# A change to a kernel

A Trainium2 kernel in raw Bass. Each change is traced through the code before it is run; then its result is given, and at the end why.

## The inputs

From the reference program:

~~~python
D_MODEL = 2048
BATCH = 1
SEQ = 256
DEPTH = 2
N_MIXERS = 2
HEAD_DIM = 128
N_QK_HEADS = D_MODEL // HEAD_DIM
N_V_HEADS = 2 * N_QK_HEADS
QK_DIM = N_QK_HEADS * HEAD_DIM
V_DIM = N_V_HEADS * HEAD_DIM
GDN_CONV_DIM = 2 * QK_DIM + V_DIM
GDN_PROJ_DIM = GDN_CONV_DIM + V_DIM + 4 * N_V_HEADS
SHORT_CONV_WIDTH = 5
CHUNK = 64
CONF_WIDTH = 31
FFN_HIDDEN = (8 * D_MODEL + 3 * 256 - 1) // (3 * 256) * 256
N_GDN_LAYERS = (DEPTH + 1) // 2
N_CONF_LAYERS = DEPTH // 2
RMS_EPS = 1e-6
LN_EPS = 1e-5
L2_EPS = 1e-6
kernel_name = "hybrid_gdn_conformer_encoder"
_drawn_inputs = setup_inputs
def setup_inputs(seed: int = 0) -> dict:
    key = jax.random.key(seed)
    ks = iter(jax.random.split(key, 32))
    f32 = jnp.float32
    nrm = lambda shape, s: jax.random.normal(next(ks), shape, f32) * s
    D = D_MODEL
    dt = jnp.exp(jax.random.uniform(next(ks), (N_GDN_LAYERS, 2, N_V_HEADS), f32,
                                    float(np.log(1e-3)), float(np.log(1e-1))))
    return {
        "x": nrm((BATCH, SEQ, D), 1.0),
        "c": nrm((BATCH, D), 1.0),
        "ada_w": nrm((DEPTH, D, 6 * D), 0.5 * D ** -0.5),
        "ada_b": nrm((DEPTH, 6 * D), 0.02),
        "norm_w": 1.0 + nrm((DEPTH, 4, D), 0.1),
        "gdn_in_w": nrm((N_GDN_LAYERS, D, GDN_PROJ_DIM), D ** -0.5),
        "gdn_conv_w": nrm((N_GDN_LAYERS, SHORT_CONV_WIDTH, GDN_CONV_DIM), SHORT_CONV_WIDTH ** -0.5),
        "gdn_A_log": jnp.log(jax.random.uniform(next(ks), (N_GDN_LAYERS, 2, N_V_HEADS), f32, 1.0, 16.0)),
        "gdn_dt_bias": dt + jnp.log(-jnp.expm1(-dt)),
        "gdn_norm_w": 1.0 + nrm((N_GDN_LAYERS, HEAD_DIM), 0.1),
        "gdn_out_w": nrm((N_GDN_LAYERS, V_DIM, D), V_DIM ** -0.5),
        "cf_pw1_w": nrm((N_CONF_LAYERS, D, 2 * D), D ** -0.5),
        "cf_pw1_b": nrm((N_CONF_LAYERS, 2 * D), 0.02),
        "cf_dw_w": nrm((N_CONF_LAYERS, CONF_WIDTH, D), CONF_WIDTH ** -0.5),
        "cf_dw_b": nrm((N_CONF_LAYERS, D), 0.02),
        "cf_ln_w": 1.0 + nrm((N_CONF_LAYERS, D), 0.1),
        "cf_ln_b": nrm((N_CONF_LAYERS, D), 0.02),
        "cf_pw2_w": nrm((N_CONF_LAYERS, D, D), D ** -0.5),
        "cf_pw2_b": nrm((N_CONF_LAYERS, D), 0.02),
        "ffn_in_w": nrm((DEPTH, D, 2 * FFN_HIDDEN), D ** -0.5),
        "ffn_out_w": nrm((DEPTH, FFN_HIDDEN, D), FFN_HIDDEN ** -0.5),
    }
def setup_inputs(seed=0):
    import zlib
    import numpy as np
    out = dict(_drawn_inputs(seed))
    spreads = {}
    factors = {'cf_pw1_b': 5.313, 'cf_dw_b': 3.037, 'cf_ln_b': 5.366, 'cf_pw2_b': 3.136}
    for name, (base, spread) in spreads.items():
        noise = np.random.default_rng([zlib.crc32(name.encode()), seed]).standard_normal(out[name].shape)
        drawn = base * np.exp(spread * noise) if base else spread * noise
        out[name] = __import__('jax').numpy.asarray(drawn.astype(out[name].dtype))
    for name, factor in factors.items():
        out[name] = (out[name] * factor).astype(out[name].dtype)
    return out
~~~

## The kernel

This version passes the check below. Parts that the changes do not touch are left out, as marked.

~~~python
import concourse.bass as bass
from concourse import mybir
from contextlib import ExitStack, contextmanager
P = 128
D = 2048
T = 256
TT = T // P
KC = D // P
NSL = 512
KT = 4
TILE = KT * NSL
HQ, HV = 16, 32
QKV = 2 * HQ * P + HV * P
NQKV = QKV // NSL
VD = HV * P
# ... lines 16 to 19 left out
HID = 5632
# ... lines 21 to 25 left out
    def __init__(self, sem, n=0):
        self.sem, self.n, self.off = sem, n, 0
# ... lines 28 to 42 left out
def build(nc, x_in, c_in, ada_w, ada_b, norm_w, gdn_in_w, gdn_conv_w, gdn_A_log, gdn_dt_bias,
          gdn_norm_w, gdn_out_w, cf_pw1_w, cf_pw1_b, cf_dw_w, cf_dw_b, cf_ln_w, cf_ln_b,
# ... lines 45 to 50 left out
    MUL, ADD, SUB, MIN = ALU.mult, ALU.add, ALU.subtract, ALU.min
    I32 = mybir.dt.int32
    G_QKV = 0
    G_Z = G_QKV + 4 * NQKV
# ... lines 55 to 67 left out
    with stack:
        def sb(name, shape, dt=F32, at=stack):
            return at.enter_context(nc.sbuf_tensor(name, shape, dt))
        def sem(name):
            return stack.enter_context(nc.semaphore(name))
# ... lines 73 to 75 left out
        d_v = dram("d_v", (TT, P, VD))
        d_z = dram("d_z", (TT, P, VD))
# ... lines 78 to 87 left out
        ones = sb("ones", [P, P])
        NV_NORM, NV_ADAB, NV_C, NV_CONV, NV_DW, NV_CF = 0, 128, 320, 336, 656, 1152
        vec = sb("vec", [P, 1232])
        V_PW1B, V_DWB, V_LNW, V_LNB = NV_CF, NV_CF + 32, NV_CF + 48, NV_CF + 64
        cond = sb("cond", [P, KC])
        mod = sb("mod", [P, 12, KC])
        aff = sb("aff", [P, 4, KC])
        cwc = sb("cwc", [P, 4, KC])
# ... lines 96 to 98 left out
        alog = sb("alog", [P, 2, 64])
# ... lines 100 to 102 left out
        aring = sb("aring", [P, 2, D], at=ada_st)
        aacc = sb("aacc", [P, 2, D], at=ada_st)
# ... lines 105 to 118 left out
        gwb = sb("gwb", [P, 4, P], at=p1)
# ... lines 120 to 122 left out
        aring0 = sb("aring0", [P, 4, D], at=p0)
        p0.close()
        h_hi = sb("h_hi", [P, KC, T], F32R, at=p1)
        h_lo = sb("h_lo", [P, KC, T], F32R, at=p1)
# ... lines 127 to 142 left out
        wba = ev[:, :, :, :].rearrange("p a t n -> p (a t n)")
        baT = ba[:, :, :].rearrange("p t c -> p (t c)")
        crow = kst[0:KC, 0, 0:P]
# ... lines 146 to 188 left out
        h_hi3 = sb("h_hi3", [P, KC, T], F32R, at=p3)
        h_lo3 = sb("h_lo3", [P, KC, T], F32R, at=p3)
# ... lines 191 to 211 left out
        pst = stack.enter_context(nc.psum_tensor("pst", [P, 4, T], F32))
        psn = stack.enter_context(nc.psum_tensor("psn", [P, 4, T], F32))
# ... lines 214 to 218 left out
        ps_o = psn[:, 0:2, :].rearrange("p a (b m) -> p (a b) m", m=P)
        ps_oT = psn[:, 2:4, :]
        w_land = [sem(f"w_land{i}") for i in range(4)]
        w_hi = sem("w_hi")
        w_lo = sem("w_lo")
        w_used = sem("w_used")
        ps_read = sem("ps_read")
        a_land = [sem(f"a_land{i}") for i in range(2)]
        a0_land = [sem(f"a0_land{i}") for i in range(4)]
        a_used = sem("a_used")
        a_fin = sem("a_fin")
        mod_ok = sem("mod_ok")
        init = sem("init")
# ... lines 232 to 238 stand in the diff
        vec_ok = sem("vec_ok")
        cond_ok = sem("cond_ok")
        sq_ok = sem("sq_ok")
        ms_ok = sem("ms_ok")
        rt_ok = sem("rt_ok")
        rs_ok = sem("rs_ok")
        xn_ok = sem("xn_ok")
        pre_tr = sem("pre_tr")
        hf_v, hf_s = sem("hf_v"), sem("hf_s")
        pre_hi = sem("pre_hi")
        pre_lo = sem("pre_lo")
        aff_ok = sem("aff_ok")
        x_up = sem("x_up")
# ... lines 252 to 276 left out
        gw_land = sem("gw_land")
        c_land, skk_land = sem("c_land"), sem("skk_land")
# ... lines 279 to 319 left out
        def invert(count, js):
            work = sinv[:, :]
            for j in js:
# ... lines 323 to 330 left out
                count.inc(nc.vector.tensor_tensor(to, to, tmp, ADD))
        def rows4(w, r0, n0):
            return w[ds(r0, KT * P), ds(n0, NSL)].rearrange("(j p) n -> p j n", p=P)
        def tile4(ap):
            return ap.rearrange("p (j n) -> p j n", n=NSL)
        gdn_in, gdn_out = gdn_in_w[0], gdn_out_w[0]
        pw1, pw2 = cf_pw1_w[0], cf_pw2_w[0]
        @block.sync
        def _(sp):
            def load_w(g, slot, src, dst=None, unsplit=0, raw=False):
                if raw:
                    sp.wait_ge(w_used, g - 3)
                elif not isinstance(g, int) or g >= 4:
                    sp.wait_ge(w_lo, g - 3 - unsplit)
                sp.dma_start(tile4(wraw[:, slot, :]) if dst is None else dst, src).then_inc(w_land[slot], 16)
            def load_ada(a, ring, flat, k):
                layer, part = flat
                slot = load_ada.slot
                load_ada.slot = 1 - slot
                if not isinstance(a, int) or a >= 2:
                    sp.wait_ge(a_used, a - 1)
                sp.dma_start(ring[:, slot, :], ada_w[layer][ds(k * P, P), ds(part * D, D)]).then_inc(a_land[slot], 16)
            load_ada.slot = 0
            def load_ada0(a):
                if a >= 4:
                    sp.wait_ge(a_used, a - 3)
                sp.dma_start(aring0[:, a % 4, :], ada_w[0][a % KC * P:(a % KC + 1) * P, a // KC * D:(a // KC + 1) * D]
                             ).then_inc(a0_land[a % 4], 16)
# ... lines 359 to 362 left out
            for r0, src in ((0, norm_w.rearrange("l n (k p) -> (l n k) p", p=P)),
                            (1, ada_b[0:1].rearrange("a (k p) -> (a k) p", p=P)),
                            (2, ada_b[1:2].rearrange("a (k p) -> (a k) p", p=P))):
                sp.dma_start(stage[0:src.shape[0], r0, :], src).then_inc(vec_land, 16)
            conv_rows = gdn_conv_w[0].rearrange("k (b p) -> (k b) p", p=P)
            for n in range(3):
                r = min(P, conv_rows.shape[0] - n * P)
                sp.dma_start(stage[0:r, 4 + n, :], conv_rows[n * P:n * P + r, :]).then_inc(vec_land, 16)
            dw_rows = cf_dw_w[0].rearrange("k (b p) -> (k b) p", p=P)
            for n in range(4):
                r = min(P, dw_rows.shape[0] - n * P)
                sp.dma_start(stage[0:r, 7 + n, :], dw_rows[n * P:n * P + r, :]).then_inc(vec_land, 16)
            r0 = 0
            for src in (cf_pw1_b, cf_dw_b, cf_ln_w, cf_ln_b):
                s = src.rearrange("a (k p) -> (a k) p", p=P)
                sp.dma_start(stage[r0:r0 + s.shape[0], 11, :], s).then_inc(vec_land, 16)
                r0 += s.shape[0]
# ... lines 380 to 399 stand in the diff
                    load_qkv(2 * i + s + 2)
            inv_view = d_inv.rearrange("(h t q) s i j -> h t q i s j", t=TT, q=4)
            def load_qk(h):
                sp.dma_start(qk[:, 0, :], d_qkn[ds(HQ + h, 1)].rearrange("a p t -> p (a t)")).then_inc(qk_land, 16)
                sp.dma_start(qk[:, 1, :], d_qkn[ds(h, 1)].rearrange("a p t -> p (a t)")).then_inc(qk_land, 16)
            def load_rr(h):
                sp.dma_start(rr[:, :, :].rearrange('p c t -> p (c t)'), d_rr[ds(h, 1)].rearrange("a c t -> (a c t)").partition_broadcast(P)).then_inc(rr_land, 16)
            def load_v(h):
                sp.dma_start(vt[:, :, :, :].rearrange("p t a m -> p t (a m)"),
                             d_v[:, :, ds(2 * P * h, 2 * P)].rearrange("t p n -> p t n")).then_inc(v_land, 16)
            def load_z(h):
                sp.dma_start(zt[:, :, :, :].rearrange("p t a m -> p t (a m)"),
                             d_z[:, :, ds(2 * P * h, 2 * P)].rearrange("t p n -> p t n")).then_inc(z_land, 16)
# ... lines 413 to 434 left out
            def store_inv():
                sp.wait_ge(c_v, C_INV)
                for part, to in ((slice(0, 16), inv_out0), (slice(16, P), inv_out)):
                    for (s0, s1), src in (((2, 6), sinv[:, :]), ((6, 8), sdec[:, 0:2]), ((0, 2), sdec[:, 2:4])):
                        sp.dma_start(d_inv[part, s0:s1].rearrange("p s i j -> p (s i j)"),
                                     src[part].rearrange("p s i j -> p (s i j)")).then_inc(to, 16)
            for z in range(NZ):
                for j in range(4):
                    load_w(G_Z + 4 * z + j, (G_Z + j) % 4, rows4(gdn_in, j * KT * P, QKV + z * NSL))
# ... lines 444 to 450 left out
            load_w(G_GO, G_GO % 4, rows4(gdn_out, 0, 0))
# ... lines 452 to 466 left out
            def load_ada2(m):
                load_ada(48 + m, aring2, (0, 3 + m // KC), m % KC)
            for j in range(1, 8):
                load_w(G_GO + j, (G_GO + j) % 4, rows4(gdn_out, j * KT * P, 0))
# ... lines 471 to 475 left out
            for n in range(1, 4):
                for j in range(8):
                    load_w(G_GO + 8 * n + j, (G_GO + j) % 4, rows4(gdn_out, j * KT * P, n * NSL))
                    load_ada2(8 * n + j)
            def load_ffn(layer, g0):
                skip = 32 * layer
                w_in, w_out, a0 = ffn_in_w[layer], ffn_out_w[layer], (80, 176)[layer]
                for j in range(8):
                    if j == 4:
                        sp.wait_ge(x_up, 2 + 4 * layer)
                        load_ada(a0, aring3, (layer, 5), 0)
                        load_ada(a0 + 1, aring3, (layer, 5), 1)
                    load_w(g0 + j, (g0 + j) % 4, rows4(w_in, (j % 4) * KT * P, (j // 4) * HID), unsplit=skip)
                    if j >= 4:
                        load_ada(a0 + j - 2, aring3, (layer, 5), j - 2)
                with sp.Fori(0, (GRP - 1) // 2) as i:
                    at = 0
                    for s in range(2):
                        n = 2 * i + s + 1
                        for j in range(12):
                            if j < 4:
                                src = rows4(w_in, j * KT * P, n * NSL)
                            elif j < 8:
                                src = rows4(w_out, (n - 1) * NSL, (j - 4) * NSL)
                            else:
                                src = rows4(w_in, (j - 8) * KT * P, HID + n * NSL)
                            load_w(g0 + 8 + 24 * i + 12 * s + j, (g0 + j) % 4, src, unsplit=skip)
                            if layer and j == 6:
                                load_ada(a0 + 6 + 2 * i + s, aring3, (1, 5), 6 + 2 * i + s)
                            if layer == 0 and j in ADA_AT:
                                flat, k = ((1, i), at) if at < 16 else ((0, 5), 6 + 2 * i + at - 16)
                                load_ada(86 + 18 * i + at, aring3, flat, k)
                                at += 1
                for j in range(4):
                    g = g0 + 8 + 12 * (GRP - 1) + j
                    load_w(g, g % 4, rows4(w_out, (GRP - 1) * NSL, j * NSL), unsplit=skip)
            load_ffn(0, G_F0)
            for i in range(4):
                for j in range(8):
                    load_w(G_P1 + 8 * i + j, (G_P1 + j) % 4, rows4(pw1, (j % 4) * KT * P, i * NSL + (j // 4) * D),
                           raw=8 * i + j >= 4)
            for j in range(4):
                load_w(G_P2 + j, (G_P2 + j) % 4, rows4(pw2, j * KT * P, 0), raw=True)
            sp.wait_ge(t_g, 4)
            sp.wait_ge(t_a, 4)
            sp.dma_start(pw2b, cf_pw2_b[0].partition_broadcast(P)).then_inc(pb_land, 16)
            with sp.Fori(1, 4) as n:
                for j in range(4):
                    load_w(G_P2 + 4 * n + j, (G_P2 + j) % 4, rows4(pw2, j * KT * P, n * NSL), unsplit=32)
# ... lines 525 to 530 left out
        def _(pe):
            mm = nc.tensor.matmul
            def tr(dst, src):
                return nc.tensor.transpose(dst, src, ident[:, :])
            unsplit = [0]
            def tile32(g, slot, ps, a, kcs, first, last, ready):
                pe.wait_ge(w_land[slot], 4 * (g - slot) + 16)
                pe.wait_ge(*ready)
                for j, kc in enumerate(kcs):
                    for t in range(TT):
                        i = mm(ps[:, t, :], a[:, kc, t * P:(t + 1) * P], wraw[:, slot, j * NSL:(j + 1) * NSL],
                               start=first and j == 0, stop=last and j == len(kcs) - 1)
                i.then_inc(w_used, 1)
            def tile(g, slot, ps, a_hi, a_lo, kcs, first, last, width=NSL, ready=None):
# ... lines 545 to 547 left out
                for j, kc in enumerate(kcs):
                    wh = whi[:, slot, j * width:(j + 1) * width]
                    for n, a in enumerate((a_hi, a_lo)):
                        for t in range(TT):
                            mm(ps[:, t, 0:width], a[:, kc, t * P:(t + 1) * P], wh,
                               start=first and j + n == 0, stop=False)
                pe.wait_ge(w_lo, g + 1 - unsplit[0])
                for j, kc in enumerate(kcs):
                    wl = wlo[:, slot, j * width:(j + 1) * width]
                    for t in range(TT):
                        i = mm(ps[:, t, 0:width], a_hi[:, kc, t * P:(t + 1) * P], wl, start=False,
                               stop=last and j == len(kcs) - 1)
                i.then_inc(w_used, 1)
            def pre(n, src):
                for q in range(4):
# ... lines 563 to 566 left out
                    ps = (pst, psn)[q % 2]
                    for j in range(4):
                        for t in range(TT):
                            i = tr(ps[:, j, t * P:(t + 1) * P], src[:, t, (4 * q + j) * P:(4 * q + j + 1) * P])
                    i.then_inc(pre_tr, 1)
            def fin(a_end, acc):
                pe.wait_ge(a_used, a_end)
                for kc in range(KC):
                    i = mm(psn[:, 0, kc:kc + 1], acc[:, kc * P:(kc + 1) * P], ones[:, 0:1], start=True, stop=True)
                i.then_inc(a_fin, 1)
            pe.wait_ge(init, 2)
            pe.wait_ge(crow_land, 16)
            nc.tensor.transpose(psn[:, 3, 0:KC], crow, ident[0:KC, 0:KC]).then_inc(crow_tr, 1)
# ... lines 580 to 586 left out
            i.then_inc(vec_tr, 1)
            pe.wait_ge(xn_ok, TT)
            pe.wait_ge(cond_ok, 1)
            for q in range(4):
                if q >= 2:
                    pe.wait_ge(xt_ok, q - 1)
                for j in range(4):
                    for t in range(TT):
                        i = tr((pst, psn)[q % 2][:, j, t * P:(t + 1) * P], y1[:, t, (4 * q + j) * P:(4 * q + j + 1) * P])
                i.then_inc(pre_tr, 1)
            pe.wait_ge(xt_ok, 4)
            fin(KC, aacc[:, 0, :])
            pe.wait_ge(mod_ok, 1)
# ... lines 600 to 612 stand in the diff
                for kc in range(KC):
                    if kc % 4 == 0:
                        pe.wait_ge((hf_v, hf_s)[kc // 4 % 2], kc // 8 + 1)
                    i = mm(psn[:, 0, :], wba[:, kc * P:(kc + 1) * P], xT[:, kc, :], start=kc == 0, stop=kc == KC - 1)
                i.then_inc(ba_done, 1)
            def gate_turn():
                pe.wait_ge(ba_T, 1)
                for t in range(TT):
                    i = tr(psn[:, 1, t * P:(t + 1) * P], baT[:, t * P:(t + 1) * P])
                i.then_inc(ba_tr, 1)
            def qkv_slice(s, par, lag1, lag2, after={}):
                S = S_QKV + s
                for j in range(4):
                    if j == 0 and (not isinstance(S, int) or S >= 2):
                        pe.wait_ge(ps_read, S - 1)
                    tile(G_QKV + 4 * s + j, (G_QKV + j) % 2, psg[:, (1 + par) % 2], h_hi, h_lo,
# ... lines 629 to 633 left out
            def lags(s, par, j, lag1, lag2):
# ... lines 635 to 642 left out
                if j == 1 and lag2 == "n":
# ... lines 644 to 646 left out
                    for b in range(2):
                        i = mm(psn[:, 2 * b:2 * b + 2, :], ones[:, :], sq[:, 2 * b:2 * b + 2, :], start=True, stop=True)
                    i.then_inc(nrm_done, 1)
                if j == 1 and lag2 == "v":
# ... lines 651 to 654 left out
                    vps = psn[:, :, :].rearrange("p (t a) b -> p t (a b)", t=TT)
# ... lines 656 to 659 left out
            def gate_sums():
                pe.wait_ge(c_init, C_TRI)
                pe.wait_ge(c_v, C_G)
                incl = psn[:, 0, 0:P].rearrange("p (t c) -> p t c", t=TT)
                cross = psn[:, 0, P:2 * P].rearrange("p (t c) -> p t c", t=TT)
                for d in range(2):
                    g = bt[:, 2, :, 64 + 32 * d:96 + 32 * d]
                    mm(incl[:, :, 32 * d:32 * d + 32], tri[:, 2 * d, :], g, start=True, stop=True)
                    i = mm(cross[:, :, 32 * d:32 * d + 32], tri[:, 2 * d + 1, :], g, start=True, stop=True)
                i.then_inc(c_p, 1)
            def gate_rows():
                pe.wait_ge(c_v, C_ROWT)
                for t in range(TT):
                    i = tr(psn[:, 2, t * P:(t + 1) * P], rowsT[:, t, :])
                i.then_inc(c_p, 1)
            def kk(n):
                pe.wait_ge(kst_land, 16 * (n + 1))
                pe.wait_ge(vb_ev, n + 1)
                for b in range(4):
                    for t in range(TT):
                        k = kst[:, b, t * P:(t + 1) * P]
                        i = mm(psn[:, b, t * P:(t + 1) * P], k, k, start=True, stop=True)
# ... lines 682 to 694 left out
            def z_slice(z, par, lag1=False, lag2=None, first=False):
                S = S_Z + z
                pe.wait_ge(ps_read, S - 1)
                for j in range(4):
# ... lines 699 to 701 left out
                    if first and j == 1:
                        pe.wait_ge(qk_land, 32)
                        pe.wait_ge(conv_done, NQKV)
                        for jt in range(2):
                            i = mm(pst[:, 2 * jt:2 * jt + 2, :], qk[:, 0, jt * P:(jt + 1) * P],
# ... lines 707 to 711 left out
            fin(48, aacc[:, 0, :])
            for z in range(2, NZ):
                z_slice(z, z % 2, first=z == NZ - 1)
            def step(h):
# ... lines 716 to 718 left out
                def u_stage(o):
                    for c in range(4):
                        t = o if c < 2 else 1 - o
                        i = mm(ps_a[:, c, :], t64[:, q, c, t, :], rv[:, q, o, c, :], start=True, stop=True)
                    i.then_inc(u_done, 1)
                def w_stage(d):
                    pe.wait_ge(lm_done, 2 * h + d + 1)
                    for c in (2 * d, 2 * d + 1):
                        for t in range(TT):
                            i = mm(ps_w[:, 2 * c + t, :], lm[:, c, t, :], inv[:, slot_of(0, c), t, :], start=True, stop=True)
                    i.then_inc(w_done, 1)
                def t_stage(d):
                    pe.wait_ge(wt_done, 2 * h + d + 1)
                    for c in (2 * d, 2 * d + 1):
                        for t in range(TT):
                            i = mm(ps_w[:, 2 * c + t, :], wt[:, c, t, :], inv[:, slot_of(1, c), t, :], start=True, stop=True)
# ... lines 735 to 739 left out
                if M:
# ... lines 741 to 744 left out
                    for jt in range(2):
                        i = mm(psg[:, 0, jt, :], qk[:, 0, jt * P:(jt + 1) * P],
# ... lines 747 to 752 left out
                if B:
                    pe.wait_ge(uc_done, 2 * b + 1)
                    for c in range(4):
                        i = mm(ps_b[:, c, :], dec[:, q, c, 0, 1, :], uu[:, 0, c, :], start=True, stop=True)
# ... lines 757 to 763 left out
                if A:
                    for c in range(4):
                        f = first(c // 2)
                        for t in range(TT):
                            i = mm(ps_n[f, c % 2, t, :], inv[f, slot_of(1, c), t, f], wt[f, c, t, f], start=True, stop=True)
                    i.then_inc(tn_done, 1)
                if B:
# ... lines 771 to 773 left out
                    for t in range(TT):
                        for v in range(2):
# ... lines 776 to 783 left out
                            for n, (seg, c, o) in enumerate(terms):
                                i = mm(ps_o[:, 2 * t + v, :], dec[:, q, c, 1, seg, :], uu[:, o, c, :],
# ... lines 786 to 794 left out
                if A:
                    pe.wait_ge(tn_ok, 2 * (h + 1))
                    for c in range(4):
                        f, s = first(c // 2), second(c // 2)
                        for t in range(TT):
                            i = mm(ps_y[s, c % 2, t, :], dec[f, par, c, 0, 2 * t, s], tnb[f, c % 2, t, :], start=True, stop=True)
# ... lines 801 to 803 left out
                    for c in range(4):
                        f, s = first(c // 2), second(c // 2)
                        for t in range(TT):
                            i = mm(ps_n[f, c % 2, t, :], yb2[s, c % 2, t, :], t64[s, par, c, t, s], start=True, stop=True)
# ... lines 808 to 818 left out
            pe.wait_ge(mod_ok, 4)
            fin(80, aacc2)
            def ffn(f, g0, s0, n_pre):
                def sl(S, par, g, kcs_tiles, a_hi, a_lo, ready=None, after=None):
                    pe.wait_ge(ps_read, S - 1)
                    for j, kcs in enumerate(kcs_tiles):
# ... lines 825 to 842 left out
                with pe.Fori(0, (GRP - 1) // 2) as i:
                    for s in range(2):
# ... lines 845 to 848 left out
                        def last(j):
                            if f == 0 and s == 1 and j == 2:
                                pe.wait_ge(mod_ok, 5 + i)
                                fin(102 + 18 * i, aacc3[:, 1, :])
                        sl(S + 5, (1, 0), g + 8, whole, h_hi3, h_lo3, after=last)
                turn(GRP - 1)
                pe.wait_ge(mod_ok, 10 + f)
# ... lines 856 to 860 left out
            def turn2(ready, src, dst, done, free):
# ... lines 862 to 864 left out
                for b in range(4):
                    for t in range(TT):
                        i = tr(dst[:, b, t * P:(t + 1) * P], src[:, t, b * P:(b + 1) * P])
                i.then_inc(done, 1)
            def pw1_pair(n, lag):
                for j in range(8):
# ... lines 871 to 875 left out
                    if j == 0 and lag:
                        turn2((ps_read, S_P1 + 2 * n), ev4[:, 1], psn, t_g, (sg_ok, n - 1))
# ... lines 878 to 882 left out
            turn2((ps_read, S_P2), ev4[:, 1], psn, t_g, (sg_ok, 3))
            unsplit[0] = 32
            pe.wait_ge(dw_ok, 3)
            for kc in range(12):
                i = mm(psg[:, 0, 0, 0:T], ones[:, :], dwo[:, kc, :], start=kc == 0, stop=kc == 11)
# ... lines 888 to 891 left out
            for m, k in enumerate(TAPS_V):
                off = k - CTAPS // 2
                a, e = max(0, -off), T - max(0, off)
                for b in range(2):
                    i = mm(psn[:, 2 * b, a:e], diag[:, b, m, :], glu[:, 2 + b, a + off:e + off], start=m == 0, stop=m == CTAPS - 1)
            i.then_inc(dwp_done, 1)
            def square_sums(q):
                pe.wait_ge(ln_s, q + 1)
                for j in range(4):
                    i = mm(psg[:, 1, 1, 0:T], ones[:, :], lnsq[:, q, j * T:(j + 1) * T], start=q + j == 0, stop=q + j == 6)
# ... lines 902 to 905 left out
            for j in range(4):
                i = mm(psg[:, 1, 0, 0:T], ones[:, :], dwo[:, 12 + j, :], start=j == 0, stop=j == 3)
# ... lines 908 to 919 left out
        def _(dve):
            tt, ts, stt = nc.vector.tensor_tensor, nc.vector.tensor_scalar, nc.vector.scalar_tensor_tensor
            unsplit = [0]
            def lo(g, j):
                dve.wait_ge(w_hi, g + 1 - unsplit[0])
                tt(wlo[:, j % 2, :], wraw[:, j % 4, :], whi[:, j % 2, :].bitcast(F32), SUB).then_inc(w_lo, 1)
            def ada(a, par, ring, acc, k, first=False):
                dve.wait_ge(a_land[par], 8 * (a - 2 * KC - par) + 16)
                c = cond[:, ds(k, 1)]
                if first:
                    ts(acc, ring[:, par, :], c, None, MUL).then_inc(a_used, 1)
                else:
                    dve.wait_ge(a_used, a)
                    stt(acc, ring[:, par, :], c, acc, MUL, ADD).then_inc(a_used, 1)
            def mod_add(n, flat):
                dve.wait_ge(a_fin, n)
                tt(mod[:, ds(flat, 1), :].rearrange("p a k -> p (a k)"), psn[:, 0, 0:KC],
                   vec[:, ds(NV_ADAB + flat * KC, KC)], ADD).then_inc(mod_ok, 1)
            def pre(n, xn, hi, lo_, hfb, mods, low0, weights=None):
                dve.wait_ge(mod_ok, mods)
                stt(aff[:, n, :], mod[:, 3 * n + 1, :], 1.0, vec[:, NV_NORM + 2 * n * KC:NV_NORM + (2 * n + 1) * KC],
                    ADD, MUL).then_inc(aff_ok, 1)
                for t in range(TT):
                    dve.wait_ge(sq_ok, TT * n + t + 1)
                    r = st[:, 2 * n, t:t + 1]
                    ts(r, r, 1.0 / D, RMS_EPS, MUL, ADD).then_inc(ms_ok, 1)
# ... lines 946 to 950 left out
                if hi is None:
                    for q in (0, 2):
                        dve.wait_ge(pre_tr, 4 * n + q + 1)
                        for j in range(4):
                            kc = 4 * q + j
                            i = ts(hfb[:, kc, :], pst[:, j, :], aff[:, n, kc:kc + 1], mod[:, 3 * n, kc:kc + 1], MUL, ADD)
                        i.then_inc(hf_v, 1)
                    return
                def low(q):
                    dve.wait_ge((hf_v, hf_s)[q % 2], 2 * n + q // 2 + 1)
                    dve.wait_ge(pre_hi, (0, 4, 8, 8)[n] + q + 1)
                    tt(lo_[:, 4 * q:4 * q + 4, :], hfb[:, q % 2], hi[:, 4 * q:4 * q + 4, :].bitcast(F32),
                       SUB).then_inc(pre_lo, 1)
                for q in (0, 2):
# ... lines 965 to 967 left out
                    for j in range(4):
                        kc = 4 * q + j
                        i = ts(hfb[:, 0, j, :], pst[:, j, :], aff[:, n, kc:kc + 1], mod[:, 3 * n, kc:kc + 1], MUL, ADD)
# ... lines 971 to 976 left out
            def post_col(n, j, yb, cw):
                dve.wait_ge(yq_ok, 8 * n + 2 * j + 2)
                yj = yb[:, :, j * NSL:(j + 1) * NSL]
                tt(yj, yj, cw[:, j * NSL:(j + 1) * NSL].unsqueeze(1).broadcast_to([P, TT, NSL]), MUL).then_inc(yc_ok, 1)
            def post(n, yb, cw):
                r = st[:, 2 * n + 1, :]
                dve.wait_ge(yq_ok, 8 * (n + 1))
                nc.vector.tensor_reduce(r, spart[:, :, :], axis=AX, op=ADD).then_inc(yr_ok, 1)
                dve.wait_ge(yr_ok, 3 * n + 1)
                ts(r, r, 1.0 / D, RMS_EPS, MUL, ADD).then_inc(yr_ok, 1)
# ... lines 987 to 991 left out
                for t in range(TT):
                    stt(x[:, t, :], yb[:, t, :], st[:, 2 * n + 1, t:t + 1], x[:, t, :], MUL, ADD).then_inc(x_up, 1)
            def cw_col(n, mods):
                dve.wait_ge(mod_ok, mods)
                stt(cwc[:, n, :], mod[:, 3 * n + 2, :], 1.0,
                    vec[:, NV_NORM + (2 * n + 1) * KC:NV_NORM + (2 * n + 2) * KC], ADD, MUL).then_inc(cwc_ok, 1)
            dve.wait_ge(cond_ok, 1)
            for n in range(2):
                for k in range(KC):
                    a = KC * n + k
                    if a == 2 * KC - 1:
                        break
                    if a == 12:
                        for t in range(TT):
                            dve.wait_ge(rt_ok, t + 1)
                            nc.vector.reciprocal(st[:, 0, t:t + 1], st[:, 0, t:t + 1]).then_inc(rs_ok, 1)
                    dve.wait_ge(a0_land[a % 4], 16 * (a // 4 + 1))
                    if k == 0:
                        ts(aacc[:, n, :], aring0[:, a % 4, :], cond[:, k:k + 1], None, MUL).then_inc(a_used, 1)
                    else:
                        dve.wait_ge(a_used, a)
# ... lines 1013 to 1019 stand in the diff
            def scaled(q):
                for j in range(4):
                    kc = 4 * q + j
                    i = ts(xT[:, kc, :], xT[:, kc, :], aff[:, 0, kc:kc + 1], mod[:, 0, kc:kc + 1], MUL, ADD)
                i.then_inc(hf_v, 1)
            def low(q):
                dve.wait_ge((hf_v, hf_s)[q % 2], q // 2 + 1)
                dve.wait_ge(pre_hi, q + 1)
                tt(h_lo[:, 4 * q:4 * q + 4, :], xT[:, 4 * q:4 * q + 4, :], h_hi[:, 4 * q:4 * q + 4, :].bitcast(F32),
                   SUB).then_inc(pre_lo, 1)
            scaled(0)
            scaled(2)
            low(0)
            lo(G_QKV, G_QKV)
            low(1)
            lo(G_QKV + 1, G_QKV + 1)
# ... lines 1036 to 1043 left out
            def gate_a():
                dve.wait_ge(c_land, 32)
                dve.wait_ge(ba_tr, 1)
                bap = psn[:, 1, :].rearrange("p (t c) -> p t c", t=TT)
                pr.inc(nc.vector.tensor_copy(bt[:, 0, :, 0:64], bap[:, :, 0:64]))
                pr.inc(tt(bt[:, 0, :, 64:128], bap[:, :, 64:128], alog[:, 1:2, :].broadcast_to([P, TT, 64]), ADD))
                pr.wait(dve)
                pr.inc(ts(bt[:, 0, :, 64:128], bt[:, 0, :, 64:128], -1.0, None, MUL))
            def gate_t():
                dve.wait_ge(ba_done, 1)
                nc.vector.tensor_copy(baT, psn[:, 0, :]).then_inc(ba_T, 1)
            def gate_b():
# ... lines 1056 to 1059 left out
                pr.inc(tt(bt[:, 2, :, 64:128], bt[:, 2, :, 64:128], alog[:, 0:1, :].broadcast_to([P, TT, 64]), MUL))
                assert pr.n == C_G
            def gate_c():
                incl = psn[:, 0, 0:P].rearrange("p (t c) -> p t c", t=TT)
                cross = psn[:, 0, P:2 * P].rearrange("p (t c) -> p t c", t=TT)
# ... lines 1065 to 1068 left out
                for t in range(TT):
                    r = rowsT[:, t, :].rearrange("p (d v k h) -> p d v k h", d=2, v=2, k=2)
                    pr.inc(tt(r[:, :, :, 0, :], dvh(incl[:, t]), dvh(bt[:, 2, t, 0:64]), ADD))
                    pr.inc(nc.vector.tensor_copy(r[:, :, :, 1, :], dvh(incl[:, t])))
                assert pr.n == C_ROWT
            def gate_d():
                dve.wait_ge(c_p, 2)
                pr.inc(nc.vector.tensor_copy(rows[:, :], psn[:, 2, :]))
                assert pr.n == C_ROWS
            def decay():
# ... lines 1079 to 1081 left out
                for d in range(2):
                    pr.inc(tt(sdec[:, 2 * d:2 * d + 2],
# ... lines 1084 to 1101 left out
            def conv(s, par, blocks):
# ... lines 1103 to 1106 left out
                for n, k in enumerate((2, 0, 1, 3, 4)):
# ... lines 1108 to 1111 left out
                    for blk in blocks:
                        w = vec[:, ds(NV_CONV + k * (QKV // P) + 4 * s + blk, 1)]
                        src, dst = pst[:, blk, a + off:b + off], cv[:, par, blk, a:b]
                        if n == 0:
                            i = ts(dst, src, w, None, MUL)
                        else:
                            i = stt(dst, src, w, dst, MUL, ADD)
# ... lines 1119 to 1122 left out
            def qkv_slice(s, par, lag, extra=()):
                g = G_QKV + 4 * s
                extra = extra or (None,) * 4
                start = isinstance(s, int) and s == 0
                if not start:
                    lo(g, G_QKV)
                ada(32 + s, par, aring, aacc[:, 0, :], s, first=start)
# ... lines 1130 to 1132 left out
                if not start:
                    lo(g + 1, G_QKV + 1)
# ... lines 1135 to 1138 left out
                lo(g + 2, G_QKV + 2)
# ... lines 1140 to 1143 left out
                lo(g + 3, G_QKV + 3)
# ... lines 1145 to 1156 left out
            for n in range(4 * NZ):
# ... lines 1158 to 1165 left out
                if n == 10:
                    mod_add(3, 2)
# ... lines 1168 to 1182 left out
            def step(h):
# ... lines 1184 to 1186 left out
                def mask(d):
                    kqf = kq0 if h < 0 else kqs
                    tt(mkf[:, d, :, d * P:(d + 2) * P], kqf[:, d], mmf[:, d, :, d * P:(d + 2) * P], MUL)
                    n = 2 - 2 * d
                    return tt(mkf[:, d, :, n * P:(n + 1) * P], kqf[:, 1 - d, :, (1 - d) * P:(2 - d) * P],
                              mmf[:, d, :, n * P:(n + 1) * P], MUL)
                def masked(kind, done):
                    for c in range(4):
                        f = dec[:, par, c, kind].rearrange("p s m -> p (s m)")
                        i = tt(f, f, mk[:, c // 2, kind].rearrange("p s m -> p (s m)"), MUL)
                    i.then_inc(done, 1)
                if A:
# ... lines 1199 to 1203 left out
                    for d in range(2):
                        for v in range(2):
                            i = tt(lm[:, 2 * d + v, :, :], dec[:, par, 2 * d + v, 0, 0:3:2, :],
# ... lines 1207 to 1216 left out
                if B:
                    dve.wait_ge(rv_done, 2 * b + 2)
                    dve.wait_ge(x_done, b + 1)
                    for d in range(2):
                        tt(rv[:, p, 1, 2 * d:2 * d + 2, :], ps_b[:, 2 * d:2 * d + 2, :], rv[:, p, 1, 2 * d:2 * d + 2, :],
                           ADD).then_inc(r2_done, 1)
                if C:
                    dve.wait_ge(osq_done, h - 1)
                    ts(oms[:, 1, :], oms[:, 0, :], 1.0 / P, RMS_EPS, MUL, ADD).then_inc(oms_done, 1)
# ... lines 1226 to 1239 left out
                if A:
                    dve.wait_ge(tn_done, h + 1)
                    for d in range(2):
                        f, s = first(d), slot_of(0, 2 * d)
                        tt(tnb[f], ps_n[f], inv[f, s:s + 2, :, f], ADD).then_inc(tn_ok, 1)
# ... lines 1245 to 1290 left out
            def ffn(f, g0, s0):
# ... lines 1292 to 1294 left out
                def mul(n, S, g_end):
# ... lines 1296 to 1299 left out
                    tt(gg[:, :, :], psg[:, (s0 + 1) % 2], sg[:, :, :], MUL).then_inc(ps_read, 1)
                def g_low(n):
                    dve.wait_ge(g_hi_ok, nm + n + 1)
                    tt(g_lo[:, :, :], pst[:, :, :], g_hi[:, :, :].bitcast(F32), SUB).then_inc(g_lo_ok, 1)
                def y_sum(S, g_end, par, j, n):
# ... lines 1305 to 1307 left out
                    tt(yj, psg[:, (s0 + par) % 2], yj, ADD).then_inc(ps_read, 1)
# ... lines 1309 to 1367 left out
            def dw(n, part):
                for m, k in part:
                    off = k - CTAPS // 2
                    a, e = max(0, -off), T - max(0, off)
                    for b in range(4):
# ... lines 1373 to 1375 left out
                        src = glu[:, b, a + off:e + off]
# ... lines 1377 to 1391 left out
            def dw_last(part):
                for m, k in part:
                    off = k - CTAPS // 2
                    a, e = max(0, -off), T - max(0, off)
                    for b in range(2):
# ... lines 1397 to 1399 left out
                        src, dst = glu[:, b, a + off:e + off], dwo[:, 12 + b, a:e]
# ... lines 1401 to 1482 left out
        def _(act):
# ... lines 1484 to 1511 left out
            def pre(n, hi_, hfb, low0):
                act.wait_ge(aff_ok, n + 1)
                def odd(q):
# ... lines 1515 to 1517 left out
                    for j in range(4):
                        kc = 4 * q + j
# ... lines 1520 to 1535 left out
            av(cond[:, :], psn[:, 3, 0:KC], ACT.Silu).then_inc(cond_ok, 1)
# ... lines 1537 to 1552 left out
            for q in range(4):
                act.wait_ge(pre_tr, q + 1)
                av(xT[:, 4 * q:4 * q + 4, :], (pst, psn)[q % 2][:, :, :], ACT.Copy).then_inc(xt_ok, 1)
# ... lines 1556 to 1558 left out
            def scaled(q):
                for j in range(4):
                    kc = 4 * q + j
# ... lines 1562 to 1585 left out
            def qk_log(s):
                act.wait_ge(nrm_done, s + 1)
                act.wait_ge(kn_ready, s)
                av(rn[:, :, :], psn[:, :, :], ACT.Ln, bias=epsr[:, 0:1]).then_inc(ln_done, 1)
# ... lines 1590 to 1592 left out
            def v_back(s):
                act.wait_ge(vb_done, s - 7)
                act.wait_ge(kn_out, 16 * s)
                av(kn[:, :, :], psn[:, :, :], ACT.Copy).then_inc(vb_ev, 1)
            def evac(s, par):
                act.wait_ge(w_used, G_QKV + 4 * s + 4)
# ... lines 1599 to 1840 left out
            for q in range(4):
# ... lines 1842 to 1844 left out
                for j in range(4):
                    kc = 4 * q + j
# ... lines 1847 to 1865 left out
        def _(pool):
# ... lines 1867 to 1872 left out
            ms(ones[:, :], 1.0).then_inc(init, 1)
# ... lines 1874 to 1926 left out
            pool.wait_ge(a_used, 48)
# ... lines 1928 to 1932 left out
            pool.wait_ge(gw_land, 64)
# ... lines 1934 to 1936 left out
            pool.wait_ge(a_fin, 3)
# ... lines 1938 to 1959 left out
            def cw(n, dst, ready):
# ... lines 1961 to 1965 left out
                pool.dma_start(dst[:, :], d_cw[n].partition_broadcast(P)).then_inc(cw_land, 16)
# ... lines 1967 to 2001 left out
~~~

## The check

Each version is built for the chip and then run in the instruction-level simulator with its race detector on. The run must end, and the outputs must be finite and agree with the reference within bounds. A version can fail by a data race, a semaphore race, a deadlock, NaN or inf, wrong values, a read of memory that it has not written, or a refusal by the build. The simulator fills memory that was never written with NaN and refuses most reads of bytes that still belong to an earlier tile.

## Change 1, to the kernel above

~~~diff
--- before.py
+++ after.py
@@ -232,7 +232,7 @@
         vec_land = sem("vec_land")
         crow_land, crow_tr = sem("crow_land"), sem("crow_tr")
         xt_ok = sem("xt_ok")
-        wba_land = sem("wba_land")
+        wba_land, half_ok = sem("wba_land"), sem("half_ok")
         ba_done, ba_T, ba_tr = sem("ba_done"), sem("ba_T"), sem("ba_tr")
         x_land = sem("x_land")
         vec_tr = sem("vec_tr")
@@ -380,20 +380,22 @@
             sp.dma_start(x[:, :, :], x_in[0].rearrange("(t p) d -> p t d", p=P)).then_inc(x_land, 16)
             for a in range(4, 2 * KC):
                 load_ada0(a)
-                if a == 16:
-                    for j in range(4):
-                        sp.dma_start(gwb[:, j, :], gdn_norm_w[0].partition_broadcast(P)).then_inc(gw_land, 16)
-                    for n, src in enumerate((gdn_A_log, gdn_dt_bias)):
-                        sp.dma_start(alog[:, n, :], src[0].rearrange("a b -> (a b)").partition_broadcast(P)).then_inc(c_land, 16)
-                if a == 20:
-                    sp.dma_start(wba.rearrange("p (j n) -> p j n", n=P),
-                                 gdn_in[:, QKV + VD:QKV + VD + P].rearrange("(j p) n -> p j n", p=P)).then_inc(wba_land, 16)
             def load_qkv(s):
                 for j in range(4):
                     load_w(G_QKV + 4 * s + j, (G_QKV + j) % 4, rows4(gdn_in, j * KT * P, s * NSL))
                     if j == 2:
                         load_ada(32 + s, aring, (0, 2), s)
-            load_qkv(0)
+            for j in range(4):
+                load_w(G_QKV + j, (G_QKV + j) % 4, rows4(gdn_in, j * KT * P, 0))
+                if j == 1:
+                    sp.dma_start(wba.rearrange("p (j n) -> p j n", n=P),
+                                 gdn_in[:, QKV + VD:QKV + VD + P].rearrange("(j p) n -> p j n", p=P)).then_inc(wba_land, 16)
+                    for n, src in enumerate((gdn_A_log, gdn_dt_bias)):
+                        sp.dma_start(alog[:, n, :], src[0].rearrange("a b -> (a b)").partition_broadcast(P)).then_inc(c_land, 16)
+                if j == 2:
+                    load_ada(32, aring, (0, 2), 0)
+            for j in range(4):
+                sp.dma_start(gwb[:, j, :], gdn_norm_w[0].partition_broadcast(P)).then_inc(gw_land, 16)
             load_qkv(1)
             with sp.Fori(0, NQKV // 2 - 1) as i:
                 for s in range(2):
@@ -600,13 +602,12 @@
             pe.wait_ge(a_used, 2 * KC - 1)
             last = 2 * KC - 1
             for kc in range(KC):
-                if kc == 0:
-                    pe.wait_ge(a0_land[last % 4], 16 * (last // 4 + 1))
-                i = mm(psn[:, 0, kc:kc + 1], aring0[:, last % 4, kc * P:(kc + 1) * P], cond[:, KC - 1:KC], start=True, stop=False)
-                if kc == KC - 1:
-                    i.then_inc(a_used, 1)
-                i = mm(psn[:, 0, kc:kc + 1], aacc[:, 1, kc * P:(kc + 1) * P], ones[:, 0:1], start=False, stop=True)
+                i = mm(psn[:, 0, kc:kc + 1], aacc[:, 1, kc * P:(kc + 1) * P], ones[:, 0:1], start=True, stop=True)
             i.then_inc(a_fin, 1)
+            pe.wait_ge(a0_land[last % 4], 16 * (last // 4 + 1))
+            for kc in range(KC):
+                i = mm(psn[:, 1, kc:kc + 1], aring0[:, last % 4, kc * P:(kc + 1) * P], cond[:, KC - 1:KC], start=True, stop=True)
+            i.then_inc(a_used, 1)
             def gate_cols():
                 pe.wait_ge(wba_land, 16)
                 pe.wait_ge(mod_ok, 2)
@@ -1013,7 +1014,11 @@
                         stt(aacc[:, n, :], aring0[:, a % 4, :], cond[:, k:k + 1], aacc[:, n, :], MUL, ADD).then_inc(a_used, 1)
             dve.wait_ge(vec_ok, 1)
             mod_add(1, 0)
-            mod_add(2, 1)
+            dve.wait_ge(a_fin, 2)
+            tt(vec[:, NV_C:NV_C + KC], psn[:, 0, 0:KC], vec[:, NV_ADAB + KC:NV_ADAB + 2 * KC], ADD).then_inc(half_ok, 1)
+            dve.wait_ge(half_ok, 1)
+            dve.wait_ge(a_used, 2 * KC)
+            tt(mod[:, 1, :], psn[:, 1, 0:KC], vec[:, NV_C:NV_C + KC], ADD).then_inc(mod_ok, 1)
             dve.wait_ge(mod_ok, 2)
             stt(aff[:, 0, :], mod[:, 1, :], 1.0, vec[:, NV_NORM:NV_NORM + KC], ADD, MUL).then_inc(aff_ok, 1)
             dve.wait_ge(aff_ok, 1)
~~~

### Trace

1. The hunks, in the diff's order.
   - Semaphores: `half_ok` is added beside `wba_land`.
   - SP: the loads of `gwb` (`gw_land`), `alog` (`c_land`) and `wba` (`wba_land`) leave the `load_ada0` loop. `load_qkv(0)` is written out. `wba` and `alog` go after tile 1, `load_ada(32)` after tile 2, and `gwb` after tile 3.
   - PE: sixteen products of `aacc[:, 1]` go to `psn[:, 0, kc]` and increment `a_fin`. Sixteen products of `aring0[:, 3]` then go to `psn[:, 1, kc]` and increment `a_used`.
   - DVE: `mod_add(2, 1)` becomes two adds through `vec[:, NV_C:NV_C + KC]`, with waits on `a_fin`, `half_ok` and `a_used`.

2. `half_ok` has one increment, from the first new add, and one wait, `dve.wait_ge(half_ok, 1)`, directly after it on the same engine. No other printed line names it, so no other increment can meet that wait. The Trainium skill's overview gives 256 semaphores per core. The kernel's total cannot be formed because several declarations are left out.

3. SP order: could a moved load block something that it needs?
   - `load_ada0(31)` waits `a_used >= 28`, which DVE reaches alone.
   - Tiles 0 to 3 have integer g below 4, so `load_w` takes no wait.
   - `load_ada(32, aring, (0, 2), 0)` waits `a_used >= 31`. DVE gives 31 increments, for a = 0 to 30, since its loop breaks at `a == 2 * KC - 1`.
   - `gwb` follows that wait and then goes out.
   - The call used slot 0 before and uses slot 0 now; `load_qkv(1)` then takes slot 1 for 33, which matches `ada(32 + s, par, ...)`.
   No cycle appears.

4. Waits of the moved loads.
   - `wba_land` gets 16 and PE waits 16 in `gate_cols`.
   - `c_land` gets 2 × 16 = 32, and `gate_a` waits 32.
   - `gw_land` gets 4 × 16 = 64, and Pool waits 64 after `a_used >= 48`.
   The totals and target bytes are unchanged. `wba` is a view of `ev` and now lands later. The printed reader is `gate_cols`, behind `wba_land`. Other early users of `ev` are in lines left out. On the printed lines this closes.

5. Is the last ring slot read before it lands? `last` = 31, slot 3, and `pe.wait_ge(a0_land[last % 4], 16 * (last // 4 + 1))` waits 16 × 8 = 128. Loads 3, 7, ..., 31 are eight, so 128 means that all of them landed. Each reload of slot 3 is held by `a_used`: load 31 waits 28, meaning that a = 27, the previous user, is done. This closes.

6. Could `h_hi` overwrite `aring0`, since `p0.close()` precedes `h_hi = sb(..., at=p1)` and may let them share bytes? The last `aring0` reader is now PE's second group, which raises `a_used` to 32. DVE waits `a_used >= 2 * KC` = 32 before the add that gives `mod_ok` 2. `aff_ok` follows `mod_ok` 2, and ACT's `pre` starts with `act.wait_ge(aff_ok, n + 1)`. DVE's own `h_lo` work follows in its stream. The chain holds.

7. Is the arithmetic right? Formerly the two products were summed in one PSUM group and `vec[NV_ADAB + KC ...]` was added. Now `vec[NV_C]` = psn0 + bias, and `mod[:, 1]` = psn1 + `vec[NV_C]`. The sum is the same, and `mod_ok` still rises once, to 2. `NV_C` covers columns 320 to 335, between the `NV_ADAB` range ending at 320 and `NV_CONV` at 336. The printed `cond` comes from `psn[:, 3, 0:KC]`, not from `vec`. `dve.wait_ge(vec_ok, 1)` stands in front of the scratch write. Each add has only one PSUM tensor input and writes SBUF in fp32, which the Trainium skill's PSUM page allows.

8. Accumulation flags: each matmul of both groups has `start=True, stop=True`. The PSUM page says that a start clears bits over the bank but not data, so `psn[:, 0, 0:16]` keeps its values while group two runs. No later matmul accumulates onto group one. Values are not harmed by the flags.

9. PSUM placement: `psn` is `[P, 4, T]` in F32 with T = 256, so each index of its second dimension is 256 × 4 = 1024 bytes. Its four entries fill 4096 bytes, two banks of 2048. `psn[:, 0]` and `psn[:, 1]` are the two halves of one bank when `psn` starts on a bank boundary. The kernel's other full-width uses fit that reading: `ones` times `sq[:, 2 * b:2 * b + 2, :]` writes `psn[:, 2 * b:2 * b + 2, :]`, 512 fp32, in one matmul, which must lie in one bank. So entries 0 and 1 share a bank, on all four quadrants.

10. Does anything order DVE's first read against PE's second group?
   - PE: the last product of group one does `i.then_inc(a_fin, 1)`, raising `a_fin` to 2. PE then waits only on `a0_land[3] >= 128` and writes `psn[:, 1, 0]` to `psn[:, 1, 15]`.
   - DVE: `dve.wait_ge(a_fin, 2)`, then `tt(vec[...], psn[:, 0, 0:KC], ...)` reads the same bank and increments `half_ok`.
   - PE never waits on `half_ok`. Its next printed wait on DVE is `mod_ok >= 2` in `gate_cols`, after group two.
   - DVE's `a_used >= 32` comes only after the first read.
   So a DVE read and sixteen PE writes in one bank and the same quadrants are both released after `a_fin` = 2, with no edge between them.

11. Could `a0_land` keep them apart? That is a DMA completion and does not depend on DVE's read. Load 31 is issued once `a_used` reaches 28, while DVE still has a = 28, 29 and 30 to process, so it may well have landed by then. If so, PE starts group two immediately while DVE is released by the same `a_fin`. If not, the separation is only timing. The bytes are disjoint, but the PSUM page says that two engines in one bank and quadrant collide even at disjoint columns, and it warns that such a read mostly returns wrong data.

12. The old code had no such pair: both products were in one group, `a_fin` came after all of it, and PE then waited for `mod_ok` 2. Other printed same-bank uses take turns, as with `ba_T` between DVE's read of `psn[:, 0, :]` and PE's write of `psn[:, 1, ...]` in `gate_turn`. DVE's second read of `psn[:, 1]` is ordered by `a_used` 32, and PE's next write to the bank by `mod_ok` 2.

13. Weighing: loads, counts, aliasing, arithmetic and operand rules close. The one fault is the unordered DVE read of `psn[:, 0, 0:KC]` beside PE's writes of `psn[:, 1, kc]` in the same bank. It is unordered on every schedule, and overlap is likely because `a_fin` = 2 releases DVE while PE goes on to group two without waiting on DVE. The residual doubt is whether the detector counts disjoint bytes in one bank; the check lists a PSUM bank conflict as a data race. The forecast is a data race.

Verdict before the run: it fails with a data race (chance of passing: 17 in 100).

### Result

The version failed with a data race.

~~~text
PsumBankConflict: PSUM bank conflict (core 0): DVE READ(psn) and the earlier PE WRITE(psn) both use PSUM bank 6, partitions 0-31, and nothing orders them: the earlier instruction is PE instruction #85 and engine DVE is only synchronized with PE instructions through #76.
Prior Instruction I-1656 :  PE Matmult out=[dt.float32@psn_set+264:[[1024, 128], [1, 1]]] in=[dt.float32@cond_set+15:[[16, 128], [1, 1]], dt.float32@aring0_set+7168:[[8192, 128], [1, 128]]] start_tensor_calc=True stop_tensor_calc=True tile_size=(128, 128) tile_position=(0, 0) 
Current Instruction I-9267 : DVE TensorTensor wait:S[a_fin]>=2 out=[dt.float32@vec_set+320:[[1232, 128], [1, 16]]] in=[dt.float32@psn_set:[[1024, 128], [1, 16]], dt.float32@vec_set+144:[[1232, 128], [1, 16]]] op=AluOpType.add  update:S[half_ok]++1
~~~

## Trying a fix

Steps 9 to 11 found this fault. The DVE read waiting on `a_fin` >= 2 is step 10's first new add, while PE instruction #85 writes `psn_set+264`, column 8 of `psn[:, 1]`, in the same bank 6. DVE is synchronized only through #76. PE has to wait for that read, which `half_ok` already reports.

~~~diff
--- before.py
+++ after.py
@@ -605,4 +605,5 @@
                 i = mm(psn[:, 0, kc:kc + 1], aacc[:, 1, kc * P:(kc + 1) * P], ones[:, 0:1], start=True, stop=True)
             i.then_inc(a_fin, 1)
+            pe.wait_ge(half_ok, 1)
             pe.wait_ge(a0_land[last % 4], 16 * (last // 4 + 1))
             for kc in range(KC):
~~~

`half_ok` rises when DVE's read of `psn[:, 0, 0:KC]` completes, so all sixteen later PE writes follow it. DVE needs only `vec_ok` and `a_fin` 2 for that read, both independent of the second group, so no cycle arises. No count or space changes, and the split around the last landing stays. The remaining risk is a fault hidden on left-out lines, such as another early user of `ev` or of the scratch columns in `vec`. Chance of passing: 88 in 100.

The patched version passed the check.

The pass confirms that the wait on `half_ok` orders all sixteen writes after DVE's read and closes no cycle; the patched version was not run on a chip. The patch cures the fault. It gives up the overlap of PE's second group with DVE's first add, while the split and the moved loads stay. That `vec_ok` does not depend on the second group follows from printed lines, although its increment is on left-out ones: PE waits for `mod_ok` 1 before either group, and `mod_add(1, 0)`, which gives it, comes after `dve.wait_ge(vec_ok, 1)`. Another possible mend is to write the second group to `psn[:, 2, kc]`, in the other bank, and to read it there.

## Why change 1 failed

The deciding rule, from the PSUM page and the message, is that PE and DVE need an order on one bank and quadrant even at different columns. The kernel above had both products in one group, with `a_fin` after all of it, and PE then waited for `mod_ok` 2 in `gate_cols`. On a chip the failing version risks `PSUM_COLLISION` and wrong read data, as the page measures for such pairs.

The trace in hindsight. One printed claim is false: step 13 says that the check lists a PSUM bank conflict as a data race, but the check as printed names no PSUM bank conflict; the run shows that it counts as one. Steps 9 and 10 hold and decided the case. The result settles the doubt in step 13: the checker does count disjoint columns of one bank. Step 6 leaned on ACT's `pre`, while the first layer appears to use the separate `scaled` code, whose opening lines are left out; step 4 left other early users of `ev` open. The patched version keeps both arrangements and passed the simulator.

To carry over. When one accumulation group is split so that its first part is read early, check that the second part's PSUM output lies in another 2 KiB bank or in other 32-partition quadrants, or that PE waits for the reader; different columns are not enough.
